# A change to a kernel

A Trainium2 kernel in raw Bass. Each change is traced through the code before it is run; then its result is given, and at the end why.

## The inputs

From the reference program:

~~~python
D_MODEL = 1024
BATCH = 1
SEQ = 512
DEPTH = 2
HEAD_DIM = 64
FOX_HEADS = 6
DIFF_HEADS = 4
DIFF_QK_DIM = 32
DIFF_V_DIM = 64
DSA_HEADS = 6
DSA_KV_DIM = 64
IDX_HEADS = 4
IDX_DIM = 64
DSA_TOPK = 256
ROPE_THETA = 500000.0
ROPE_FRACTION = 4
Q_BLOCK = 128
NORM_EPS = 1e-6
FFN_HIDDEN = -(-8 * D_MODEL // (3 * 256)) * 256
MIX_WIDTH = FOX_HEADS * HEAD_DIM + DIFF_HEADS * DIFF_V_DIM + DSA_HEADS * HEAD_DIM
SPLIT_SIZES = (
    FOX_HEADS * HEAD_DIM,
    FOX_HEADS * HEAD_DIM,
    FOX_HEADS * HEAD_DIM,
    FOX_HEADS,
    DIFF_HEADS * 2 * DIFF_QK_DIM,
    DIFF_HEADS * 2 * DIFF_QK_DIM,
    DIFF_HEADS * DIFF_V_DIM,
    DSA_HEADS * HEAD_DIM,
    DSA_KV_DIM,
    DSA_KV_DIM,
    IDX_HEADS * IDX_DIM,
    IDX_DIM,
    IDX_HEADS,
)
IN_WIDTH = sum(SPLIT_SIZES)
GRID_W = 64
CTX_LEN = 256
ROPE_THETA_2 = 10000.0
A_HEADS = 8
A_KV_HEADS = 2
A_WINDOW = 128
A_BLOCK = 128
B_HEADS = 8
B_Q_LORA = 384
B_KV_LORA = 256
B_NOPE = 64
B_ROPE = 32
B_V = 64
B_BLOCK = 128
def setup_inputs(seed=0):
    out = dict(first_inputs(seed))
    for name, value in second_inputs(seed + 1).items():
        if name != "x":
            out[name + "_2"] = value
    return out
def setup_inputs(seed=0):
    import zlib
    import numpy as np
    out = dict(_drawn_inputs(seed))
    spreads = {}
    factors = {'attn_norm': 4.018,
     'fox_qn': 8.0,
     'fox_kn': 8.0,
     'diff_qn': 8.0,
     'diff_kn': 8.0,
     'diff_lk1': 4.837,
     'diff_lq2': 2.741,
     'diff_subln': 8.0,
     'dsa_qn': 8.0,
     'dsa_kn': 8.0,
     'ffn_norm': 4.813,
     'ctx_2': 3.185,
     'ada_b_2': 8.0,
     'norm_g_2': 8.0,
     'a_sink_2': 8.0,
     'b_q_norm_g_2': 8.0,
     'b_w_uq_2': 5.306,
     'b_kv_norm_g_2': 8.0,
     'c_rpb_2': 8.0}
    for name, (base, spread) in spreads.items():
        noise = np.random.default_rng([zlib.crc32(name.encode()), seed]).standard_normal(out[name].shape)
        drawn = base * np.exp(spread * noise) if base else spread * noise
        out[name] = __import__('jax').numpy.asarray(drawn.astype(out[name].dtype))
    for name, factor in factors.items():
        out[name] = (out[name] * factor).astype(out[name].dtype)
    return out
~~~

## The kernel

This version passes the check below. Parts that the changes do not touch are left out, as marked.

~~~python
from contextlib import ExitStack
import numpy as np
import concourse.bass as bass
from concourse import mybir
F32 = mybir.dt.float32
F32R = mybir.dt.float32r
ALU = mybir.AluOpType
ACT = mybir.ActivationFunctionType
AX = mybir.AxisListType
ds = bass.ds
P = 128
DM = 1024
KD = DM // P
S = 512
CTX = 256
DEPTH = 2
# ... lines 17 to 32 left out
FFN = 2816
KF = FFN // P
# ... lines 35 to 40 left out
CH = 16
ROWS = [("fox_qn", 64), ("fox_kn", 64), ("diff_qn", 32), ("diff_kn", 32), ("dsa_qn", 64), ("dsa_kn", 64),
# ... lines 43 to 58 left out
CONST_W = _n
# ... lines 60 to 74 left out
    put("colmask", np.tile(np.where(ok[::-1], 0, NEG), (2, 1)))
# ... lines 76 to 97 left out
    def add(self, counts, times=1):
        for k, v in counts.items():
            self[k] = self[k] + v * times
    def at(self, counts, i):
        b = Base(self)
        for k, v in counts.items():
            b[k] = self[k] + i * v
        return b
class Chain:
    def __init__(self, sem):
        self.sem, self.n = sem, 1
# ... lines 109 to 114 left out
def build_program(nc, I, consts, out):
    ctx = ExitStack()
    with ctx:
        BASE, END = 16512, 229344
        off = [BASE]
        def at(name, shape, dt, offset):
            size = int(np.prod(shape[1:])) * 4
            assert offset + size <= END, (name, offset + size)
            return nc.alloc_sbuf_tensor_at(name, shape, dt, offset=offset)
# ... lines 124 to 151 left out
        R = X0 + KD * S * 4
# ... lines 153 to 194 left out
        act_hi = at("act_hi", [P, KF, S], F32R, R + 32768)
        act_lo = at("act_lo", [P, KF, S], F32R, R + 32768 + 45056)
# ... lines 197 to 228 left out
        q_c = at("q_c", [P, KD, S], F32, B1)
        k_c = at("k_c", [P, KD, ALL], F32, B1 + 16384)
# ... lines 231 to 236 stand in the diff
        gate_row = at("gate_row", [P, DM], F32, R)
        final_row = at("final_row", [P, DM], F32, R + 4096)
# ... lines 239 to 279 left out
        masked_dram = nc.dram_tensor("masked_scratch", [CH // 2, P, 2, 14, 64], F32).ap()
        sems = {}
        def semaphore(name):
            sems[name] = ctx.enter_context(nc.semaphore(name))
            return sems[name]
        class Signals:
            pass
        sig = Signals()
        sig.x_loaded = semaphore("x_loaded")
        sig.x_half0 = semaphore("x_half0")
        sig.x_half1 = semaphore("x_half1")
        sig.consts = semaphore("consts")
        sig.pad_done = semaphore("pad_done")
        sig.pad_store = semaphore("pad_store")
        sig.out_stored = semaphore("out_stored")
        sig.out_scaled = semaphore("out_scaled")
        sig.w_high_done = semaphore("w_high_done")
        sig.w_low_done = semaphore("w_low_done")
        sig.w_used = semaphore("w_used")
        sig.bank_done = semaphore("bank_done")
        sig.evac_act = semaphore("evac_act")
        sig.evac_vec = semaphore("evac_vec")
        sig.sq_ready = semaphore("sq_ready")
        sig.sq_added = semaphore("sq_added")
        sig.ctx_copied = semaphore("ctx_copied")
        sig.gate_scaled = semaphore("gate_scaled")
        sig.silu_scaled = semaphore("silu_scaled")
        sig.sum_step = semaphore("sum_step")
        sig.root_ready = semaphore("root_ready")
        sig.inv_ready = semaphore("inv_ready")
        sig.full_ready = semaphore("full_ready")
        sig.part_high = semaphore("part_high")
        sig.part_low = semaphore("part_low")
        sig.ctx_part = semaphore("ctx_part")
        sig.staged_ready = semaphore("staged_ready")
        sig.qk_bank = semaphore("qk_bank")
        sig.qk_ready = semaphore("qk_ready")
        sig.scores_ready = semaphore("scores_ready")
        sig.max_ready = semaphore("max_ready")
        sig.probs_ready = semaphore("probs_ready")
        sig.probs_turned = semaphore("probs_turned")
        sig.turned_ready = semaphore("turned_ready")
        sig.turned_second = semaphore("turned_second")
        sig.sum_inverse = semaphore("sum_inverse")
        sig.o_ready = semaphore("o_ready")
        sig.o_done = semaphore("o_done")
        sig.eps_ready = semaphore("eps_ready")
        sig.parts_squared = semaphore("parts_squared")
        sig.parts_summed = semaphore("parts_summed")
        sig.parts_rooted = semaphore("parts_rooted")
        sig.parts_ready = semaphore("parts_ready")
        sig.gate_signed = semaphore("gate_signed")
        sig.gate_logs = semaphore("gate_logs")
        sig.gate_ready = semaphore("gate_ready")
        sig.gates_summed = semaphore("gates_summed")
        sig.gate_copied = semaphore("gate_copied")
        sig.gate_low = semaphore("gate_low")
        sig.idx_rotated = semaphore("idx_rotated")
        sig.z_store0 = semaphore("z_store0")
        sig.z_store1 = semaphore("z_store1")
        sig.z_load0 = semaphore("z_load0")
        sig.silu_ready = semaphore("silu_ready")
# ... lines 342 to 348 stand in the diff
        sig.mod_ready = semaphore("mod_ready")
        sig.side_landed = semaphore("side_landed")
        sig.ada_landed0 = semaphore("ada_landed0")
        sig.ada_landed1 = semaphore("ada_landed1")
        sig.ada_half = semaphore("ada_half")
        sig.ada_added = semaphore("ada_added")
        sig.ada_done = semaphore("ada_done")
        sig.ada_taken = semaphore("ada_taken")
        sig.cond_ready = semaphore("cond_ready")
        sig.x_turned = semaphore("x_turned")
        sig.w_gated = semaphore("w_gated")
        sig.gate_stored = semaphore("gate_stored")
        sig.gate_landed = semaphore("gate_landed")
        sig.x_copied = semaphore("x_copied")
        sig.idx_staged = semaphore("idx_staged")
        sig.idx_turned = semaphore("idx_turned")
        sig.idx_copied = semaphore("idx_copied")
        sig.idx_scores = semaphore("idx_scores")
        sig.idx_relu = semaphore("idx_relu")
        sig.idx_used = semaphore("idx_used")
        sig.combined = semaphore("combined")
        sig.inverse_wide = semaphore("inverse_wide")
        sig.qk_high = semaphore("qk_high")
        sig.wide_ready = semaphore("wide_ready")
        sig.o_scaled = semaphore("o_scaled")
        sig.fold_ready = semaphore("fold_ready")
        sig.fold_taken = semaphore("fold_taken")
        sig.pair_squared = semaphore("pair_squared")
        sig.pair_summed = semaphore("pair_summed")
        sig.pair_rooted = semaphore("pair_rooted")
        sig.pair_inverse = semaphore("pair_inverse")
        sig.pair_wide = semaphore("pair_wide")
        sig.pair_done = semaphore("pair_done")
        sig.keep_ready = semaphore("keep_ready")
        sig.half_scored = semaphore("half_scored")
        sig.sink_ready = semaphore("sink_ready")
        sig.sink_exp = semaphore("sink_exp")
        sig.rope_staged = semaphore("rope_staged")
        sig.keys_staged = semaphore("keys_staged")
        sig.pair_staged = semaphore("pair_staged")
        names = list(sems)
        landed = [ctx.enter_context(nc.semaphore(f"w_landed{i}")) for i in range(2)]
        vec_chain, act_chain, pool_chain, pe_chain, sp_chain = (
            ctx.enter_context(nc.semaphore(n)) for n in ("vec_steps", "act_steps", "pool_steps", "pe_steps", "sp_steps"))
# ... lines 393 to 395 left out
        def cst(name):
            lo, hi = CONST_AT[name]
            return con[:, lo:hi]
# ... lines 399 to 421 left out
        def claim(e, bank):
            if bank in bank_free:
                name, value = bank_free[bank]
                e.wait_ge(sems[name], value)
# ... lines 426 to 436 left out
        class Stage:
            counts = {}
            paced = 0
            chase = False
            aside = False
            joined = False
# ... lines 443 to 446 left out
        class Product(Stage):
            ring = 8
            def __init__(self, mode, src, groups, kts, width, hi, lo, evac, tokens=S, k_at=0, paced=0, joined=False):
# ... lines 450 to 454 left out
                self.all_banks = self.tiles * (2 if self.spill else 1)
# ... lines 456 to 462 stand in the diff
                self.per.update(evac.counts(self))
                self.counts = {k: v * groups for k, v in self.per.items()}
                if self.pieces % 2 == 0:
                    self.per["pair"] = self.pieces // 2
                self.counts["pair"] = self.pieces * groups // 2
# ... lines 468 to 472 left out
            def order(self):
# ... lines 474 to 495 left out
            def sync(self, e, B, L, ch):
                for b, i, odd in self.each(B):
                    at_k = 0
                    for j, nk in enumerate(self.kts):
                        if self.held and i == 0 and j == 1:
                            e.wait_ge(sig.scores_ready, B["scores_ready"])
# ... lines 502 to 509 stand in the diff
                        cut(e, B, j + odd, self.kts[j] * self.columns(i))
# ... lines 511 to 517 left out
            def scalar(self, e, B, L, ch):
                for b, i, odd in self.each(B):
                    self.cuts(e, b, i, odd, cut_high)
                    self.evac.scalar(e, b, L, self, i, ch)
# ... lines 522 to 525 left out
            def beside(self, e, B, L, i, j, n):
                pass
            def tensor(self, e, B, L, ch):
# ... lines 529 to 531 left out
                for b, i, odd in self.each(B):
                    k0, width = self.k_at, self.columns(i)
                    for j, nk in enumerate(self.kts):
# ... lines 535 to 537 left out
                        first, last = j == 0, j == self.pieces - 1
# ... lines 539 to 609 left out
            def __init__(self, c, heads, width, at_, gains, turn):
                self.c, self.heads, self.width, self.at, self.gains, self.turn = c, heads, width, at_, gains, turn
# ... lines 612 to 624 left out
            def __init__(self, hi, lo, norm):
                super().__init__("tok", None, len(IN_GROUPS), [4, 4], 512, hi, lo, RowsOut(self.target), paced=KD)
                self.norm, self.early = norm, 1
                n = len(self.parts)
                self.counts.update({"sum_step": 1, "root_ready": 1, "inv_ready": 1, "side_landed": 16 * 4,
                                    "parts_squared": n, "parts_summed": n, "parts_rooted": n, "parts_ready": n,
                                    "gate_signed": 1, "gate_logs": 1, "gate_ready": 1, "gates_summed": 1, "gate_copied": 1, "gate_low": 1,
                                    "idx_rotated": 1, "idx_staged": 1, "idx_turned": 3, "idx_copied": 3, "idx_scores": 6, "idx_relu": 12,
                                    "idx_used": 12})
# ... lines 634 to 908 left out
            def scalar(self, e, B, L, st, i, ch):
                pass
# ... lines 911 to 917 left out
            def __init__(self, dst, scale=1.0, view=lambda a: a):
                self.dst, self.scale, self.view = dst, scale, view
# ... lines 920 to 937 left out
            def scalar(self, e, B, L, st, i, ch):
                self.share(e, B, L, st, i, 0)
# ... lines 940 to 942 left out
            def __init__(self, dst):
                super().__init__(lambda i, m, t0: dst(i, m))
            def scalar(self, e, B, L, st, i, ch):
                e.wait_ge(sig.inv_ready, B["inv_ready"] + 1)
                self.share(e, B, L, st, i, 0)
# ... lines 948 to 962 left out
            def __init__(self, gate=None, follow=None):
                self.gate, self.follow = gate, follow
# ... lines 965 to 987 left out
            def __init__(self, k0, buf):
                self.k0, self.buf = k0, buf
            def counts(self, st):
                return {"evac_act": st.all_banks, "z_store0": 16 * (st.tiles // 2), "z_store1": 16 * (st.tiles // 2)}
# ... lines 992 to 1007 left out
            def __init__(self, k0):
                self.k0 = k0
                g = VEC_AT["b_q_norm_g_2"]
                self.gain = lambda c: cols[:, g + c:g + c + 1]
# ... lines 1012 to 1050 left out
            def gpsimd(self, e, B, L, ch):
                for b, i, odd in self.each(B):
                    self.evac.gpsimd(e, b, L, self, i, ch)
        class InvertedOut(CopyOut):
            def __init__(self, group, dst, view=lambda a: a):
                super().__init__(dst, view=view)
                self.group = group
# ... lines 1058 to 1064 left out
            def __init__(self, *args, **kw):
                super().__init__(*args, **kw)
                self.counts.update({"sum_step": 1, "root_ready": 1, "inv_ready": 1})
# ... lines 1068 to 1098 left out
            def __init__(self, *args, **kw):
                super().__init__(*args, **kw)
                self.counts["side_landed"] = 16 * self.pieces
# ... lines 1102 to 1109 left out
        class GateUp(Product):
            ring = 7
            late = ("bank_done", "gate_scaled", "silu_ready", "silu_scaled", "prod_ready", "part_high", "part_low", "sum_step", "root_ready", "inv_ready")
            def __init__(self, hi, lo, evac, norm):
                super().__init__("feat", None, FFG, [4, 4], 512, hi, lo, evac, paced=KD)
                self.norm, self.early = norm, 1
                self.per["bank_done"] = 2
                self.counts["bank_done"] = 2 * FFG
                self.counts.update({"sum_step": 1, "root_ready": 1, "inv_ready": 1})
                self.ada = Modulation()
                self.counts.update(self.ada.counts)
# ... lines 1121 to 1129 left out
            def scalar(self, e, B, L, ch):
                for b, i, odd in self.each(B):
                    if i == 0:
                        self.norm.root_wide(e, b)
                    self.cuts(e, b, i, odd, cut_high)
                    self.evac.scalar(e, b, L, self, i, ch)
# ... lines 1136 to 1150 left out
            def gpsimd(self, e, B, L, ch):
                for b, i, odd in self.each(B):
                    self.evac.gpsimd(e, b, L, self, i, ch)
# ... lines 1154 to 1179 left out
        class GatedOut(Evac):
# ... lines 1181 to 1189 left out
            def scalar(self, e, B, L, st, i, ch):
                for m in range(2):
                    e.wait_ge(sig.gate_scaled, B["gate_scaled"] + m + 1)
                    e.activation(gated[:, m, :], gated[:, m, :], ACT.Silu).then_inc(sig.silu_ready, 1)
                for m in range(2):
                    e.wait_ge(sig.prod_ready, B["prod_ready"] + m + 1)
                    e.activation(act_hi[:, i * 2 + m, :], gated[:, m, :], ACT.Copy).then_inc(sig.part_high, 1)
            def gpsimd(self, e, B, L, st, i, ch):
                for m in range(2):
                    e.wait_ge(sig.silu_ready, B["silu_ready"] + m + 1)
                    e.tensor_tensor(gated[:, m, :], gated[:, m, :], inv_wide[:], ALU.mult).then_inc(sig.silu_scaled, 1)
            def gates(self, e, B, st, i):
                for m in range(2):
                    self.need(e, B, st, m)
                    e.wait_ge(sig.part_low, B["part_low"])
                    e.tensor_tensor(gated[:, m, :], ps[:, st.bank(i, m), :], inv_wide[:], ALU.mult).then_inc(sig.gate_scaled, 1)
            def products(self, e, B, st, i):
# ... lines 1207 to 1210 left out
                for m in range(2):
                    e.wait_ge(sig.part_high, B["part_high"] + m + 1)
# ... lines 1213 to 1219 stand in the diff
                self.tiles, self.spill, self.tokens, self.width, self.all_banks = KD, False, S, DM, KD
                self.paced = paced
                self.pieces, self.next_size, self.groups, self.first_bank = len(kts), 2048, 1, 0
                self.counts = {"piece": self.pieces, "pair": self.pieces // 2, "w_high_done": self.pieces,
                               "w_low_done": self.pieces, "w_used": self.pieces, "bank_done": KD - 1}
# ... lines 1225 to 1233 left out
            def all_cuts(self, e, B, cut):
                for j in range(1 + self.early, self.pieces):
                    cut(e, B, j, self.kts[j] * DM)
                if self.next_size:
                    cut(e, B, self.pieces, self.next_size)
            def scalar(self, e, B, L, ch):
                for j in range(1 + self.early, self.pieces):
                    cut_high(e, B, j, self.kts[j] * DM)
                    if self.guest and j == 4:
# ... lines 1243 to 1252 stand in the diff
                for j, nk in enumerate(self.kts):
                    need_piece(e, B, j)
                    wh = w_high[j % 2][:, 0:nk * DM].rearrange("p (k c) -> p k c", k=nk)
                    wl = w_low[j % 2][:, 0:nk * DM].rearrange("p (k c) -> p k c", k=nk)
                    first, last = j == 0, j == self.pieces - 1
                    for m in range(KD):
# ... lines 1259 to 1262 left out
                        for kk in range(nk):
                            if self.paced and m == 0:
                                e.wait_ge(sig.part_low, B["part_low"] - self.paced + k + kk + 1)
                            mm = three(e, ps[:, bank, :], wh[:, kk, m * P:(m + 1) * P], wl[:, kk, m * P:(m + 1) * P],
                                       self.hi[:, k + kk, :], self.lo[:, k + kk, :], "w", first and kk == 0, last and kk == nk - 1)
                        if last:
                            release(bank, B, self.evac.taken(self, m))
                            if m < KD - 1:
# ... lines 1271 to 1276 stand in the diff
            def __init__(self, L, name, squares_, size, opens=False):
                self.opens = opens
                self.gain = lambda k: cols[:, VEC_AT[name] + L * KD + k:VEC_AT[name] + L * KD + k + 1]
                self.squares_, self.size = squares_, size
                self.counts = {"part_high": KD, "part_low": KD, "sq_ready": KD, "sq_added": KD - 1}
# ... lines 1282 to 1297 left out
            def cut_chunk(self, e, B, k):
                e.wait_ge(sig.part_high, B["part_high"] + k + 1)
                e.scalar_tensor_tensor(out=h1_lo[:, k, :], in0=x_t[:, k, :], scalar=self.gain(k), in1=h1_hi[:, k, :].bitcast(F32),
                                       op0=ALU.mult, op1=ALU.subtract).then_inc(sig.part_low, 1)
            def cut_piece(self, e, B):
                cut_low(e, B, 1, self.size)
            def gpsimd(self, e, B, L, ch):
                for k in range(1, KD):
                    e.wait_ge(sig.sq_ready, B["sq_ready"] + k + 1)
                    if k > 1:
                        e.wait_ge(sig.sq_added, B["sq_added"] + k - 1)
                    e.tensor_tensor(square_sum[:], square_sum[:], self.squares_[:, k % 2, :], ALU.add).then_inc(sig.sq_added, 1)
# ... lines 1310 to 1337 left out
        class Split(Stage):
            def __init__(self, src, hi, lo, reverse=False, first=0, cut=None):
                turn = (lambda a: backwards(a)) if reverse else (lambda a: a)
                self.src = lambda k: turn(src[:, k, :])
                self.hi, self.lo = ((lambda k, a=a: a[:, k, :].rearrange("p (r c) -> p r c", c=64) if reverse else a[:, k, :]) for a in (hi, lo))
                self.first, self.cut = first, cut
                self.counts = {"part_high": KD - first, "part_low": KD - first}
            def scalar(self, e, B, L, ch):
                for k in range(self.first, KD):
                    e.activation(self.hi(k), self.src(k), ACT.Copy).then_inc(sig.part_high, 1)
                    if self.cut and k == self.first:
                        cut_high(e, B, 1, self.cut)
# ... lines 1350 to 1355 left out
        class Parts:
            def __init__(self, early, late):
                self.early, self.late = early, late
# ... lines 1359 to 1365 left out
        class WideUnit:
            def __init__(self, kind, group, head, chunk, t0, tiles, q, k, value, q_low=None, k_low=None):
                self.q_low, self.k_low = q_low, k_low
                self.kind, self.group, self.head, self.chunk, self.t0, self.tiles = kind, group, head, chunk, t0, tiles
                self.q, self.k, self.value = q, k, value
                self.cols = len(tiles) * P
        class WidePairs(Stage):
            ORDER = (("H0", 0), ("T1", 0), ("T1", 1), ("H0", 1), ("T1", 2), ("H1", 0), ("H0", 2), ("H1", 1), ("T0", 0), ("H1", 2), ("T0", 1), ("T0", 2))
            def __init__(self, units, turns, first_turn, prologue, o_all, vector_banks, grid=False, lows=()):
# ... lines 1375 to 1391 left out
                N, U = len(self.steps), len(units)
# ... lines 1393 to 1559 left out
            def scalar(self, e, B, L, ch):
                def copy_turned(i, bank):
                    _, g, dst, _, rows_, n, _, kind = self.turns[i]
                    e.wait_ge(sig.qk_bank, B["qk_bank"] + i + 1)
                    if i >= self.prologue and g >= 2:
                        last = max(s for s in range(self.N) if self.unit(s).group == g - 2)
# ... lines 1566 to 1600 left out
                def sink_exp(u):
                    a, b = self.col[self.first[u]], self.col[self.final[u] + 1]
                    e.wait_ge(sig.sink_ready, B["sink_ready"] + u + 1)
                    e.activation(sink_part[:, a:b], sink_part[:, a:b], ACT.Exp).then_inc(sig.sink_exp, 1)
# ... lines 1605 to 1607 left out
                def load_z(u):
                    x = self.units[u]
                    if u:
                        e.wait_ge(sig.wide_ready, B["wide_ready"] + (u if self.grid else u - u % 2))
                    e.dma_start(self.spread(u)[1], z_dram[:, x.chunk, x.t0:x.t0 + x.cols]).then_inc(sig.z_load0, 16)
                def load_bias(p):
                    e.dma_start(bias2[p % 2][:, :, 1:15, :], masked_dram[p]).then_inc(sems[f"bias_load{p % 2}"], 16)
                for i in range(self.prologue):
                    copy_turned(i, i)
                for par in range(2):
                    e.wait_ge(sems[f"z_store{par}"], B[f"z_store{par}"])
                load_z(0)
# ... lines 1620 to 1626 stand in the diff
                        copy_probs(s)
                    for i in self.mid.get(s, [])[:1]:
# ... lines 1629 to 1653 left out
            def vector(self, e, B, L, ch):
# ... lines 1655 to 1676 left out
                def grid_max(s, m):
                    (u, js), b = self.steps[s], self.base(s)
                    j = js[0]
                    if j == 0 and m == 0 and u:
# ... lines 1681 to 1687 stand in the diff
                    c = slice(2 * s + m, 2 * s + m + 1)
                    alone(e)
                    ch.step(e.tensor_tensor_reduce(a, a, bias, 1.0, seed2[:, c], ALU.add, ALU.max, max2[:, c]))
                    ch.wait(e)
                    e.tensor_scalar(neg_max2[:, c], max2[:, c], -1.0, None, ALU.mult).then_inc(sig.max_ready, 1)
                def sink_in(u):
# ... lines 1694 to 1696 left out
                    e.tensor_tensor(view(sink_part), view(neg_max2), bc(sink[:, x.head:x.head + 2].unsqueeze(1), [P, len(x.tiles), 2]),
                                    ALU.add).then_inc(sig.sink_ready, 1)
                def invert(u):
                    a, b = self.col[self.first[u]], self.col[self.final[u] + 1]
                    e.wait_ge(sig.probs_ready, B["probs_ready"] + 2 * self.final[u] + 2)
                    if self.units[u].kind == "window":
                        e.wait_ge(sig.sink_exp, B["sink_exp"] + u + 1)
# ... lines 1704 to 1710 left out
                    e.tensor_copy(dst, bc(sums_inv2[:, a:b].unsqueeze(2), [P, b - a, 64])).then_inc(sig.staged_ready, 1)
# ... lines 1712 to 1727 left out
                def low_part(k):
                    e.wait_ge(sig.part_high, B["part_high"] + k + 1)
                    e.tensor_tensor(o2_early_lo[:, k, :], o_all2[:, k, :], o2_hi[:, k, :].bitcast(F32), ALU.subtract).then_inc(sig.part_low, 1)
                def gate_wide(u):
                    x = self.units[u]
                    e.wait_ge(sig.inverse_wide, B["inverse_wide"] + u + 1)
                    e.wait_ge(sig.z_load0, B["z_load0"] + 16 * (u + 1 if self.grid else u + 2 - u % 2))
                    if u > 1 or (u and self.grid):
                        e.wait_ge(sig.o_scaled, B["o_scaled"] + (u if self.grid else u - 1))
# ... lines 1737 to 1740 left out
                    e.tensor_tensor(w, i, z, ALU.mult).then_inc(sig.wide_ready, 1)
                if not self.grid:
                    for kv in range(2):
                        key = qkv_a[:, :, 512 + 64 * kv:576 + 64 * kv]
                        e.tensor_copy(key_stage[kv][:].rearrange("p t (c w) -> p t c w", c=2),
                                      bc(key.unsqueeze(2), [P, NA, 2, 64])).then_inc(sig.keys_staged, 1)
                for i in range(self.prologue):
                    low_turned(i, i)
                def grid_iteration(s):
                    if s == self.N:
# ... lines 1751 to 1760 stand in the diff
                    if s - 1 in self.cut_at:
                        p, c = self.cut_at[s - 1]
# ... lines 1763 to 1784 left out
            def gpsimd(self, e, B, L, ch):
                if not self.grid:
                    e.tensor_copy(kvx[:, :, :, 128:160], bc(k_rope.unsqueeze(2), [P, NA, BH, 32])).then_inc(sig.rope_staged, 1)
                for u, x in enumerate(self.units):
                    e.wait_ge(sig.wide_ready, B["wide_ready"] + u + 1)
                    e.wait_ge(sig.o_done, B["o_done"] + u + 1)
                    e.tensor_tensor(self.o_all[:, x.chunk, x.t0:x.t0 + x.cols], o_raw2[:, 0:x.cols], self.spread(u)[0], ALU.mult).then_inc(sig.o_scaled, 1)
# ... lines 1792 to 1803 left out
        class PairAhead(Stage):
            counts = {"qk_high": 2, "qk_ready": 2}
            aside = joined = True
            def scalar(self, e, B, L, ch):
                e.wait_ge(sig.evac_act, B["evac_act"])
                e.wait_ge(sig.evac_vec, B["evac_vec"])
                for par in range(2):
                    e.wait_ge(sems[f"z_store{par}"], B[f"z_store{par}"])
                for c in range(2):
                    pair_high(e, 0, c)
# ... lines 1814 to 1842 stand in the diff
        for name, w in VEC_ROWS:
            VEC_AT[name] = n
            n += w
        FIRST, LOADS = 3 + len(VEC_ROWS), 1 + len(ROWS) + 1
        class Start(Stage):
# ... lines 1848 to 1851 left out
            def __init__(self, follow):
                self.follow = follow
            def sync(self, e, B, L, ch):
                first = layers[0][1]
                for half in range(2):
                    src = I["x"][0][:, 512 * half:512 * half + 512].rearrange("(t p) d -> p t d", p=P)
                    e.dma_start(x_rows[:, 0:NT, 512 * half:512 * half + 512], src).then_inc(sems[f"x_half{half}"], 16)
                    first.load(e, B, 0, 0, half)
                e.dma_start(con[:, P:], consts[:, P:]).then_inc(sig.consts, 16)
                for name, w in ROWS:
                    lo, hi = ROW_AT[name]
                    src = bass.AP(I[name].tensor, 0, [[0, P], [w, DEPTH], [1, w]])
                    e.dma_start(rows[:, :, lo:hi], src).then_inc(sig.consts, 16)
                e.dma_start(sink[:], bass.AP(I["a_sink_2"].tensor, 0, [[0, P], [1, 8]])).then_inc(sig.consts, 16)
            def gpsimd(self, e, B, L, ch):
                e.memset(pad_rows[:], 0.0).then_inc(sig.pool_prep, 1)
                e.memset(ones[:], 1.0).then_inc(sig.pool_prep, 1)
                e.wait_ge(sig.pool_prep, B["pool_prep"] + 2)
                e.dma_start(pad_rows[:, 0:15, 48:79], I["c_rpb_2"][0]).then_inc(sig.pad_done, 16)
                e.wait_ge(sig.pad_done, B["pad_done"] + 16)
                e.dma_start(pad_dram, pad_rows[:]).then_inc(sig.pad_store, 16)
                e.wait_ge(sig.pad_store, B["pad_store"] + 16)
# ... lines 1874 to 1886 left out
            def vector(self, e, B, L, ch):
                follow = Base(B)
# ... lines 1889 to 1907 left out
                ch.step(e.tensor_copy(band_r[:, 0:P], cst("before")))
# ... lines 1909 to 1945 left out
            def __init__(self, kind, group, n, chunk, row0, width, value):
                self.kind, self.group, self.n, self.chunk = kind, group, n, chunk
                self.row0, self.width, self.value = row0, width, value
            def rows(self, m):
                return slice(self.row0 + m * self.width, self.row0 + (m + 1) * self.width)
        class CausalPairs(Stage):
# ... lines 1952 to 1954 left out
            def __init__(self):
# ... lines 1956 to 1970 left out
                N, U = len(self.steps), len(self.units)
# ... lines 1972 to 2287 left out
            def __init__(self, l, sum_bank, wide_banks, context=None):
                self.l, self.sum_bank, self.wide_banks, self.context = l, sum_bank, wide_banks, context
                self.halves = [(x_t, S, 0, 0), (xc_t, CTX, S, 1)]
                self.summed = self.halves[:1] if context else self.halves
                self.nv = len(self.summed)
                self.counts = {"sq_ready": self.nv * KD, "sq_added": self.nv * (KD - 1), "sum_step": 1, "root_ready": 1, "inv_ready": 1,
                               "staged_ready": 2, "inverse_wide": 2, "full_ready": KD, "part_high": KD, "part_low": KD}
# ... lines 2295 to 2398 left out
            def __init__(self, parts, tmp):
                self.parts, self.tmp = parts, tmp
# ... lines 2401 to 2415 left out
        class GateIn(Stage):
            aside = joined = True
            def sync(self, e, B, L, ch):
                e.wait_ge(sig.gate_stored, B["gate_stored"] + 16)
                e.wait_ge(sig.evac_vec, B["evac_vec"])
                e.dma_start(gate_first[:], across(gate_dram)).then_inc(sig.gate_landed, 16)
        class RowsProduct(WideProduct):
            PIECES = 4
            def __init__(self, src, hi, lo):
                self.src, self.hi, self.lo = src, hi, lo
                self.pieces, self.next_size, self.groups, self.first_bank = self.PIECES, 0, 1, 0
                self.paced, self.all_banks, self.first_size = KD, 2 * NT, 2 * DM
                self.counts = {"piece": self.pieces, "pair": self.pieces // 2, "w_high_done": self.pieces,
                               "w_low_done": self.pieces, "w_used": self.pieces - 1}
# ... lines 2430 to 2481 left out
            def tensor(self, e, B, L, ch):
# ... lines 2483 to 2490 left out
                for j in range(self.pieces):
# ... lines 2492 to 2494 left out
                    last = j == self.pieces - 1
                    for bank in range(2 * NT):
                        t, h = bank // 2, bank % 2
                        half, tokens = slice(512 * h, 512 * h + 512), slice(t * P, (t + 1) * P)
                        for kk in range(2):
                            k = 2 * j + kk
                            if bank == 0:
                                e.wait_ge(sig.part_low, B["part_low"] - KD + k + 1)
# ... lines 2503 to 2511 left out
        def down_rows(L, k, nk):
# ... lines 2513 to 2518 left out
        gains = [(Gained(L, "attn_norm", gated, 2048, L == 0), Gained(L, "ffn_norm", ffn_squares, 2048)) for L in range(DEPTH)]
        context = ContextIn()
        mod_norms = [ModNorm(0, 6, (7, 0), context), ModNorm(1, 0, (1, 2))]
        def layer_one(L):
            attention, ffn = gains[L]
            last = L == DEPTH - 1
            return [
                attention, InProduct(h1_hi, h1_lo, attention), CausalPairs(),
                Split(o_all1, o1_hi, o1_lo, first=3, cut=2 * DM),
# ... lines 2528 to 2534 stand in the diff
            stages[1].first_bank, stages[-1].first_bank = (1 if stages is layers[0] else 2), 2
        layers[-1][-1].guest = context
        def from_in(mode, c0, width, evac, w="ab_in_w_2", kind=Product, **kw):
            return kind(mode, lambda L, g, k0, nk: by_k(I[w][0], k0, nk, ds(g * width + c0, width)), kw.pop("groups", 1), [4, 4],
                           width, h2_hi, h2_lo, evac, **kw)
        pad_windows = bass.AP(pad_dram.tensor, 0, [[2048, CH], [1, 64], [128, 16], [1, 64]])
        def bias_source(h, half):
            return pad_windows[ds(h, 1), :, 1 - half:15 - half, :].rearrange("h u r c -> (h u) r c")
        def window_mla_units():
# ... lines 2544 to 2567 left out
            beside = [qkv_r[:, :, a:a + 256].rearrange("p b (m c) -> p m b c", m=2) for a in (0, 256)]
# ... lines 2569 to 2589 left out
        def grid_units():
            units, first_turn = [], []
            whole = [(t, 0, NT, None) for t in range(NT)]
            for p in range(CH // 2):
# ... lines 2594 to 2600 left out
                units.append(WideUnit("grid", p, 2 * p, p, 0, whole, q, k, value, q_low, k_low))
            return units, [], first_turn, 0
# ... lines 2603 to 2609 stand in the diff
            from_in("tok", QA, 512, CopyOut(lambda i, m, t0: qkv_a[:, m, 0:512], HD ** -0.5), tokens=ALL, paced=KD),
            KeysIn("tok", None, 1, [4, 4], 288, h2_hi, h2_lo, CopyOut(lambda i, m, t0: qkv_a[:, m, 512:800]), tokens=ALL, joined=True),
# ... lines 2612 to 2626 left out
            Product("feat", lambda L, g, k0, nk: by_k(I["ab_out_w_2"][0], k0, nk, ds(g * 512, 512)), 2, [4, 4], 512, o2_hi, Parts(o2_early_lo, o2_lo),
                    AddOut(0, follow=mod_norms[1]), tokens=ALL, paced=KD),
# ... lines 2629 to 2635 stand in the diff
            PairAhead(),
            from_in("tok", 2 * DM, 512, CopyOut(lambda i, m, t0: v_c[:, m, ds(i * 512, 512)]), w="c_in_w_2", groups=2, tokens=ALL, joined=True),
            grid,
# ... lines 2639 to 2642 left out
        block_two[block_two.index(window_mla) + 2].guards = ((6, "o_done"), (7, "wide_ready"))
        for a, b in zip(block_two, block_two[1:]):
            if isinstance(a, ModNorm):
                b.first_bank, b.early = (1, 3)[a.l], 1
# ... lines 2647 to 2654 stand in the diff
            a.next_size = b.first_size
            if b.joined:
# ... lines 2657 to 2660 left out
        def enter(e, B, before, but=()):
            for n in sorted({n for s in before for n, v in s.counts.items() if v and n not in STREAM + but}):
                e.wait_ge(sems[n], B[n])
        def run(e, engine, ch, barrier=True):
            for n in SIGNALS[engine]:
                e.sem_inc(sems[n], HEAD_START if n in PIPELINED else 1)
# ... lines 2667 to 2669 left out
            def play(e, B, L, stages, before):
                for s in stages:
                    f, used = METHODS[engine](s)
                    if used:
                        if barrier and before and not s.joined:
                            paced = engine == "tensor" and s.paced > 0
# ... lines 2676 to 2685 left out
                    if not s.aside:
                        before = [s]
# ... lines 2688 to 2697 left out
                   "vector": method("vector", lambda s: s.vector), "tensor": method("tensor", lambda s: s.tensor),
                   "gpsimd": method("gpsimd", lambda s: s.gpsimd)}
# ... lines 2700 to 2708 stand in the diff
                       "x_turned", "idx_turned", "idx_scores", "inverse_wide", "pair_summed", "pair_wide", "half_scored"],
            "gpsimd": ["sq_added", "silu_scaled", "staged_ready", "bias_masked", "pool_prep", "o_scaled", "pair_squared", "pair_staged", "rope_staged", "fold_taken"],
# ... lines 2711 to 2734 left out
def kernel(**inputs):
# ... lines 2736 to 2744 left out
    consts = nc.dram_tensor("tables", (P, CONST_W), F32, kind="ExternalInput").ap()
# ... lines 2746 to 2749 left out
~~~

## The check

Each version is built for the chip and then run in the instruction-level simulator with its race detector on. The run must end, and the outputs must be finite and agree with the reference within bounds. A version can fail by a data race, a semaphore race, a deadlock, NaN or inf, wrong values, a read of memory that it has not written, or a refusal by the build. The simulator fills memory that was never written with NaN and refuses most reads of bytes that still belong to an earlier tile. The race detector takes semaphore waits and drains, with what follows from them, as order. Queue order serves between TensorE's matmuls and transposes, except in the row-tile case below; on another engine it does not order a compute instruction's write after an earlier compute instruction's read, whatever the distance. It also counts as data races, when nothing orders them, two engines on one PSUM bank and 32-partition quadrant, reads included; two matmuls from different row tiles of one tiling mode into one bank and quadrant; and two Pool instructions in which different Q7 cores both read or both write the same 16 partitions, the cores being counted from each operand's start partition. A wait on an engine's compute instruction covers its earlier compute instructions. Most reads of SBUF or PSUM bytes last written under another tensor's name are refused, padding included.

## Change 1, to the kernel above

~~~diff
--- before.py
+++ after.py
@@ -231,6 +231,7 @@
         v_c = at("v_c", [P, NA, DM], F32, B1 + 40960)
         zc_out = at("zc_out", [P, 2, S], F32, B1 + 65536)
         bias2 = [at(f"bias2_{i}", [P, 2, 16, 64], F32, (R, R2 + 16384)[i]) for i in range(2)]
+        mask_tables = [at(f"mask_table{i}", [P, 2, 14, 64], F32, R + 7168 * i) for i in range(4)]
         oc_hi = at("oc_hi", [P, KD, S], F32R, B1)
         oc_lo = at("oc_lo", [P, KD, S], F32R, B1 + 16384)
         gate_first = at("gate_first", [P, DM], F32, B1 + 68352 + 1920)
@@ -342,7 +343,8 @@
         sig.prod_ready = semaphore("prod_ready")
         sig.bias_load0 = semaphore("bias_load0")
         sig.bias_load1 = semaphore("bias_load1")
-        sig.bias_raw = semaphore("bias_raw")
+        sig.bias_raw0 = semaphore("bias_raw0")
+        sig.bias_raw1 = semaphore("bias_raw1")
         sig.bias_masked = semaphore("bias_masked")
         sig.bias_stored = semaphore("bias_stored")
         sig.pool_prep = semaphore("pool_prep")
@@ -456,7 +458,6 @@
                 self.pieces = len(kts)
                 self.next_size, self.first_size, self.first_bank = 2048, kts[0] * width, 0
                 self.early, self.warm, self.held, self.guards = 0, 0, False, ()
-                self.masks, self.slot = None, 0
                 self.gates_next = False
                 self.per = {"piece": self.pieces, "pair": 0, "w_high_done": self.pieces, "w_low_done": self.pieces,
                             "w_used": self.pieces, "bank_done": self.all_banks - 1}
@@ -502,8 +503,6 @@
                             e.wait_ge(sig.z_load0, B["z_load0"])
                         load_piece(e, b, j + odd, self.src(L, i, at_k, nk), nk, self.width)
                         at_k += nk
-                        if self.masks:
-                            self.masks.beside_load(e, B, self.slot + i * self.pieces + j)
             def cuts(self, e, B, i, odd, cut):
                 for j in range(1, self.pieces):
                     if not (i == 0 and j <= self.early):
@@ -1213,7 +1212,7 @@
                     e.tensor_tensor(act_lo[:, i * 2 + m, :], gated[:, m, :], act_hi[:, i * 2 + m, :].bitcast(F32),
                                     ALU.subtract).then_inc(sig.part_low, 1)
         class WideProduct(Product):
-            guest = None
+            guest = masks = None
             def __init__(self, src, kts, hi, lo, evac, paced=0, early=0, guards=()):
                 self.early, self.guards = early, guards
                 self.mode, self.src, self.kts, self.hi, self.lo, self.evac = "feat", src, kts, hi, lo, evac
@@ -1243,10 +1242,14 @@
                         self.guest.load(e)
                     if self.guest and j == 8:
                         self.guest.rows(e, B, ch)
+                    if self.masks:
+                        self.masks.beside(e, B, j)
                 if self.next_size:
                     cut_high(e, B, self.pieces, self.next_size)
             def vector(self, e, B, L, ch):
                 self.all_cuts(e, B, cut_low)
+                if self.masks:
+                    self.masks.stored(e, B)
                 self.evac.vector(e, B, L, self, 0, ch)
             def tensor(self, e, B, L, ch):
                 k = 0
@@ -1271,6 +1274,13 @@
                                 mm.then_inc(sig.bank_done, 1)
                     mm.then_inc(sig.w_used, 1)
                     k = k + nk
+        class MaskingProduct(WideProduct):
+            def __init__(self, *args, **kw):
+                super().__init__(*args, **kw)
+                self.masks = MaskedBias()
+                self.counts.update(MaskedBias.counts)
+            def gpsimd(self, e, B, L, ch):
+                self.masks.mask(e, B)
         class Gained(Stage):
             chase = True
             late = ("sq_ready", "sq_added", "part_high", "part_low")
@@ -1620,7 +1630,6 @@
                 if not self.grid:
                     load_z(1)
                 if self.grid:
-                    e.wait_ge(sig.bias_stored, B["bias_stored"])
                     load_bias(1)
                 for s in range(-1, self.N + 1):
                     if 0 <= s < self.N and self.rest[s]:
@@ -1681,7 +1690,7 @@
                         name = f"bias_load{u % 2}"
                         e.wait_ge(sems[name], B[name] + 16 * (u // 2 + u % 2))
                     elif j == 0 and m == 0:
-                        e.wait_ge(sig.bias_masked, B["bias_masked"])
+                        e.wait_ge(sig.bias_load0, B["bias_load0"])
                     ch.wait(e)
                     a = flat[:, b + 1024 * m:b + 1024 * m + 512]
                     bias = bias2[u % 2][:, m, 7 - 2 * j:15 - 2 * j, :].rearrange("p r c -> p (r c)")
@@ -1751,10 +1760,10 @@
                         gate_piece(e, {n: B[n] for n in ("gate_landed", "pair")}, 1, gate_row, 3)
                     if s + 1 < self.N:
                         context_max(s + 1)
-                        grid_max(s + 1, 0)
                     if 0 <= s < self.N:
                         copy_probs(s)
                     if s + 1 < self.N:
+                        grid_max(s + 1, 0)
                         grid_max(s + 1, 1)
                     if s in self.ends:
                         invert(self.ends[s])
@@ -1814,29 +1823,34 @@
             def vector(self, e, B, L, ch):
                 for c in range(2):
                     pair_low(e, B, 0, c, c + 1)
-        class MaskedBias(Stage):
-            counts = {"bias_raw": 64 * (CH // 2), "bias_masked": CH // 2, "bias_stored": 16 * (CH // 2 - 1)}
-            aside = joined = True
-            order = (1, 2, 3, 4, 5, 6, 7, 0)
-            table = bias2[0][:, :, 1:15, :]
-            def gpsimd(self, e, B, L, ch):
-                mask = cst("colmask").unsqueeze(1).unsqueeze(1).to_broadcast([P, 2, 14, 64])
-                for n in range(len(self.order)):
-                    e.wait_ge(sig.bias_raw, B["bias_raw"] + 64 * (n + 1))
-                    e.tensor_tensor(self.table, self.table, mask, ALU.add).then_inc(sig.bias_masked, 1)
-            def beside_load(self, e, B, n):
-                before = lambda name: B[name] - self.counts[name]
-                if n == 0:
-                    e.wait_ge(sig.part_low, B["part_low"])
-                elif n < len(self.order):
-                    e.wait_ge(sig.bias_masked, before("bias_masked") + n)
-                    e.dma_start(masked_dram[self.order[n - 1]], self.table).then_inc(sig.bias_stored, 16)
-                    e.wait_ge(sig.bias_stored, before("bias_stored") + 16 * n)
-                if n < len(self.order):
+        class MaskedBias:
+            PAIRS = CH // 2
+            LOADS, STORES = {2: (0, 1), 3: (2, 3), 6: (4, 5), 7: (6, 7)}, {4: (0, 1), 5: (2, 3), 8: (4, 5), 9: (6, 7)}
+            counts = {"bias_raw0": 32 * PAIRS, "bias_raw1": 32 * PAIRS, "bias_masked": PAIRS, "bias_stored": 16 * PAIRS}
+            def beside(self, e, B, j):
+                for n in self.LOADS.get(j, ()):
+                    if n >= 4:
+                        e.wait_ge(sig.bias_stored, B["bias_stored"] + 64)
                     for m in range(2):
                         for half in range(2):
-                            e.dma_start(bias2[0][64 * half:64 * half + 64, m, 1:15, :],
-                                        bias_source(2 * self.order[n] + m, half)).then_inc(sig.bias_raw, 16)
+                            e.dma_start(mask_tables[n % 4][64 * half:64 * half + 64, m, :, :], bias_source(2 * n + m, half)).then_inc(sems[f"bias_raw{n // 2 % 2}"], 16)
+                for n in self.STORES.get(j, ()):
+                    e.wait_ge(sig.bias_masked, B["bias_masked"] + n + 1)
+                    e.dma_start(masked_dram[n], mask_tables[n % 4][:]).then_inc(sig.bias_stored, 16)
+            def mask(self, e, B):
+                mask = cst("colmask").unsqueeze(1).unsqueeze(1).to_broadcast([P, 2, 14, 64])
+                for n in range(self.PAIRS):
+                    name = f"bias_raw{n // 2 % 2}"
+                    e.wait_ge(sems[name], B[name] + 128 * (n // 4 + 1))
+                    table = mask_tables[n % 4][:]
+                    e.tensor_tensor(table, table, mask, ALU.add).then_inc(sig.bias_masked, 1)
+            def stored(self, e, B):
+                e.wait_ge(sig.bias_stored, B["bias_stored"] + 16 * self.PAIRS)
+        class BiasAhead(Stage):
+            counts = {"bias_load0": 16}
+            aside = True
+            def scalar(self, e, B, L, ch):
+                e.dma_start(bias2[0][:, :, 1:15, :], masked_dram[0]).then_inc(sig.bias_load0, 16)
         VEC_ROWS = [("attn_norm", 16), ("ffn_norm", 16), ("norm_g_2", 16), ("final_g_2", 8), ("b_q_norm_g_2", 3),
                     ("b_kv_norm_g_2", 2), ("c_2", 8), ("c_ctx_2", 8), ("ada_b_2", 48)]
         VEC_AT, n = {}, 0
@@ -2528,7 +2542,7 @@
                 WideProduct(lambda L, k, nk: by_k(I["w_out"], k, nk, slice(0, DM), L), [2] * 4, Parts(o1_early_hi, o1_hi),
                             Parts(o1_early_lo, o1_lo), AddOut(follow=ffn), paced=KD, early=1, guards=((6, "o_done"), (7, "wide_ready"))),
                 ffn, GateUp(h1_hi, h1_lo, GatedOut(), ffn),
-                WideProduct(down_rows, [1] * 2 + [2] * 10, act_hi, act_lo, AddOut(follow=mod_norms[0] if last else gains[L + 1][0]), paced=KF),
+                (WideProduct if last else MaskingProduct)(down_rows, [1] * 2 + [2] * 10, act_hi, act_lo, AddOut(follow=mod_norms[0] if last else gains[L + 1][0]), paced=KF),
             ]
         layers = [layer_one(L) for L in range(DEPTH)]
         for stages in layers:
@@ -2603,7 +2617,6 @@
         pairs_, lows = window_mla_units()
         window_mla = WidePairs(*pairs_, o_all2, {"window": 1, "mla": 2}, lows=lows)
         grid = WidePairs(*grid_units(), o_all3, {"grid": 1}, grid=True)
-        masked_bias = MaskedBias()
         block_two = [
             context, ModGain(),
             mod_norms[0],
@@ -2629,7 +2642,7 @@
             GateOut(),
             mod_norms[1],
             from_in("feat", 3 * DM, 512, SiluOut(0, zc_out), w="c_in_w_2", groups=2, paced=KD),
-            masked_bias, GateIn(),
+            BiasAhead(), GateIn(),
             from_in("feat", 0, 512, CopyOut(lambda i, m, t0: q_c[:, i * 4 + m, :].rearrange("p (r c) -> p r c", c=64), HD ** -0.5, view=backwards),
                     w="c_in_w_2", groups=2, joined=True),
             from_in("feat", DM, 512, CopyOut(lambda i, m, t0: k_c[:, i * 4 + m, t0:(S if t0 == 0 else ALL)]), w="c_in_w_2", groups=2, tokens=ALL, joined=True),
@@ -2647,8 +2660,6 @@
                 b.warm = 14
             if isinstance(b, QueriesUp):
                 b.warm = 9
-        for n, s in enumerate(block_two[block_two.index(masked_bias) + 2:block_two.index(grid) - 1]):
-            s.masks, s.slot = masked_bias, 4 * n
         start = Start(gains[0][0])
         products = [s for stages in layers + [block_two] for s in stages if isinstance(s, Product)]
         for a, b in zip(products, products[1:]):
@@ -2700,9 +2711,9 @@
         PIPELINED = ("qk_bank", "scores_ready", "max_ready", "probs_ready", "probs_turned", "turned_ready", "o_ready", "o_done")
         HEAD_START = 16
         SIGNALS = {
-            "sync": ["consts", "x_half0", "x_half1", "side_landed", "ada_landed0", "ada_landed1", "out_stored", "gate_stored", "gate_landed", "bias_raw", "bias_stored"],
+            "sync": ["consts", "x_half0", "x_half1", "side_landed", "ada_landed0", "ada_landed1", "out_stored", "gate_stored", "gate_landed"],
             "scalar": ["x_loaded", "out_scaled", "turned_second", "o_done", "sq_ready", "root_ready", "part_high", "qk_ready", "qk_high", "probs_ready", "parts_squared", "parts_rooted", "gate_logs", "gate_copied", "z_store0",
-                       "z_store1", "silu_ready", "cond_ready", "idx_copied", "idx_relu", "evac_act", "ctx_part", "ctx_copied", "wide_ready", "fold_ready", "pair_rooted", "sink_exp"],
+                       "z_store1", "silu_ready", "cond_ready", "idx_copied", "idx_relu", "evac_act", "ctx_part", "ctx_copied", "wide_ready", "fold_ready", "pair_rooted", "sink_exp", "bias_raw0", "bias_raw1", "bias_stored"],
             "vector": ["eps_ready", "parts_summed", "parts_ready", "gate_signed", "gate_ready", "gate_low", "idx_rotated", "idx_staged", "ada_taken", "ada_half", "ada_added", "inv_ready", "full_ready", "part_low", "gate_scaled", "max_ready", "turned_ready", "sum_inverse",
                        "prod_ready", "x_copied", "w_gated", "mod_ready", "idx_used", "combined", "evac_vec", "keys_staged", "pair_inverse", "pair_done", "keep_ready", "sink_ready"],
             "tensor": ["ada_done", "bank_done", "sum_step", "qk_bank", "scores_ready", "probs_turned", "o_ready", "gates_summed",
~~~

### Trace

1. Hunks in order.
   - `mask_tables`: four [P,2,14,64] F32 tensors at `R + 7168*i`.
   - `bias_raw` becomes `bias_raw0` and `bias_raw1`.
   - `Product` loses `masks`, `slot` and the sync `beside_load` call.
   - `WideProduct` gets `guest = masks = None`, `beside` in scalar and `stored` in vector.
   - `MaskingProduct` is new and has a gpsimd method.
   - Grid scalar drops the `bias_stored` wait before `load_bias(1)`. Grid vector waits `bias_load0` instead of `bias_masked`.
   - `grid_max(s + 1, 0)` moves after `copy_probs(s)`.
   - `MaskedBias` is rewritten and `BiasAhead` is new.
   - Layer 0's down product becomes `MaskingProduct`. The block-two list swaps `masked_bias` for `BiasAhead()`, and the slot loop goes.
   - `SIGNALS`: the two raw semaphores and `bias_stored` move from sync to scalar.

2. Space. One table holds 2*14*64*4 = 7168 bytes, and the fourth ends at R+28672. `act_hi` starts at R+32768, so the down product's operand is not touched. The range fits h1_hi and h1_lo of 16384 bytes each, but their addresses are in left-out lines.

3. Could a table load overwrite operands of GateUp? The first load is at j=2, after `cut_high(e, B, 2, ...)`. That cut reuses `w_high[0]`, so it has to follow `w_used` of down piece 0. The wait inside `cut_high` is left out, but two-slot reuse requires it. Down piece 0's matmuls are queued behind every GateUp matmul, and the Trainium skill's TensorE page says MATMULs complete in program order. Reads of h1 by TensorE are therefore finished.

4. Load counts. Each n issues 2*2 = 4 DMAs of 16, i.e. 64.
   - j=2 loads n=0,1, giving raw0 +128. j=3 loads n=2,3, giving raw1 +128.
   - j=6 loads n=4,5 on raw0 and reaches +256. j=7 loads n=6,7 on raw1 and reaches +256.
   - The declared count is 32*8 = 256 each.
   - Pool waits: n=0,1 on raw0+128; n=2,3 on raw1+128; n=4,5 on raw0+256; n=6,7 on raw1+256.
   
   Can a wait be met by a mixture of increments? The DMA page of the Trainium skill warns that DMAs sharing a semaphore may fill each other's count. Here each threshold is the full sum of what has been issued on that semaphore. The n=4 loads are issued only after stores 0..3 landed, and those follow Pool's wait at 128. No partial threshold exists.

5. Store counts. j=4 waits `bias_masked` +1 and +2 and stores n=0,1; j=5 waits +3 and +4 and stores n=2,3. At j=6 the wait is `B["bias_stored"] + 64`, with exactly four stores issued. Reloading tables 0..3 follows all of their reads. j=8 and j=9 store n=4..7, for a total of 128 = 16*8. There are 2+10 = 12 pieces and early is 0, so j runs 1..11 and every key is visited.

6. Deadlock inside the product? Scalar at j=4 needs Pool's two adds, which need only the raw0 loads issued at j=2. Scalar at j=9 needs adds 7 and 8, whose loads went out at j=7. Vector's `stored` wait comes after `all_cuts`, so all the low cuts TensorE needs have been issued. No circular wait appears.

7. Is reuse of the table bytes after the product ordered? Layer 1's `Gained` rewrites h1. Its input is `x_t`, updated by `self.evac.vector`, which follows `e.wait_ge(sig.bias_stored, B["bias_stored"] + 16 * self.PAIRS)`. Anything consuming the evacuated rows is behind all eight stores. The next names are written afresh before their reads.

8. Sources of the new work. `bias_source` reads `pad_dram`. The Start gpsimd code waits `pad_store` before its later signals, and scalar reaches layer 0's last stage through many gpsimd signals, such as `silu_scaled` by way of prod and part. `colmask` lies in `con`; the DMA is counted in `consts` in Start, and Pool has crossed stage barriers and vector-fed signals since then. The Start waits are partly left out.

9. Operands. The Pool add has only SBUF operands, all starting at partition 0, so each core stays on its own partitions. Each load writes a [64,14,64] half from a 14-row source slice. Two halves and two m values fill the whole table before the `[:]` store, under the table's own name. `masked_dram[n]` has the same shape.

10. `BiasAhead` writes `bias2[0][:, :, 1:15, :]`, bytes within R..R+8192. The old guard was sync's wait on `part_low`. The new stage is `aside` but not `joined`, so scalar enters on the counts of the SiluOut product, including `evac_act` and both `z_store` semaphores. The last bank came from matmuls paced by every `part_low`, so the old order is still implied. `gate_row` shares R, but its printed grid use is guarded by `if s == self.N:` context at the end, as before. Reading masked_dram[0] is ordered through vector's `stored` wait.

11. `bias_load0` arithmetic. `BiasAhead` declares 16, so grid's B already includes it. The u=0 wait is B; u=2 waits B+16, the first load_bias(0-parity) within grid; u=4 waits B+32. These agree with grid's own loads. Rows read are `7 - 2*j : 15 - 2*j` for j=0..3, i.e. 1..14, all loaded. The base of `bias_load0` is not in the printed SIGNALS rows, and its handling is in left-out lines that already served `bias_load0` and `z_load0`.

12. Removed waits. Sync no longer waits on masking. Its load_piece keeps its own waits, and `GateIn` keeps `gate_stored` and `evac_vec`. `load_bias(1)` needs masked_dram[1], which landed long before. Destination `bias2[1]` at R2+16384 used to be preceded by the `bias_stored` wait. Grid's stage barrier and the prior `z_store` waits remain.

13. Moved `grid_max(s + 1, 0)`. Does vector's `copy_probs(s)` need anything that follows max(s+1,0)? It needs transposes of step s. In ORDER, T1 pieces sit among H0 pieces and T0 comes last. Those transposes need exponentials of step s, whose maxima are already issued. A cycle would form if scalar had to exponentiate s+1 before s. Scalar's order is partly left out, so this stays open, though nothing printed forms the cycle. Chain waits still cover `context_max`, since the chain waits for its latest step.

14. Python-level check. `MaskedBias` is instantiated only in `layer_one`, after its definition. No printed use of `masked_bias`, `bias_raw` or `slot` remains. One more semaphore stays within the 256 on the core, of which some are reserved.

15. Weighing. Counts, buffer reuse and lifetimes close on printed lines, save where left-out lines are noted above. The riskiest new access is the load into `mask_tables` over former operand bytes, closed by piece-buffer reuse at j=2 on one side and by vector's `stored` wait on the other. Residual risk is a hang from the moved max or hidden overlap at R. The forecast is that the version should pass.

Verdict before the run: it passes the check (chance of passing: 80 in 100).

### Result

The version passed the check.

## Why change 1 passed

A near version failed with a semaphore race:

~~~text
SemaphoreRace: Pool (I-21809) waits for semaphore $157 bias_raw >= 129, which can be met by Activation (I-1489) (incremented it to 17), Activation (I-1490) (incremented it to 33), Activation (I-1491) (incremented it to 49), Activation (I-1492) (incremented it to 65), Activation (I-1493) (incremented it to 81), Activation (I-1494) (incremented it to 97), Activation (I-1495) (incremented it to 113), Activation (I-1496) (incremented it to 129) and also by Activation (I-1500) (incremented it to 145), Activation (I-1501) (incremented it to 161), Activation (I-1502) (incremented it to 177), Activation (I-1503) (incremented it to 193), Activation (I-1504) (incremented it to 209), Activation (I-1505 [cut]
~~~

From that version to this one (the hunks that bear on the fault; 4 others are left out):

~~~diff
--- before.py
+++ after.py
@@ -344,5 +344,6 @@
         sig.bias_load0 = semaphore("bias_load0")
         sig.bias_load1 = semaphore("bias_load1")
-        sig.bias_raw = semaphore("bias_raw")
+        sig.bias_raw0 = semaphore("bias_raw0")
+        sig.bias_raw1 = semaphore("bias_raw1")
         sig.bias_masked = semaphore("bias_masked")
         sig.bias_stored = semaphore("bias_stored")
@@ -1822,5 +1827,5 @@
             PAIRS = CH // 2
             LOADS, STORES = {2: (0, 1), 3: (2, 3), 6: (4, 5), 7: (6, 7)}, {4: (0, 1), 5: (2, 3), 8: (4, 5), 9: (6, 7)}
-            counts = {"bias_raw": 64 * PAIRS, "bias_masked": PAIRS, "bias_stored": 16 * PAIRS}
+            counts = {"bias_raw0": 32 * PAIRS, "bias_raw1": 32 * PAIRS, "bias_masked": PAIRS, "bias_stored": 16 * PAIRS}
             def beside(self, e, B, j):
                 for n in self.LOADS.get(j, ()):
@@ -1829,5 +1834,5 @@
                     for m in range(2):
                         for half in range(2):
-                            e.dma_start(mask_tables[n % 4][64 * half:64 * half + 64, m, :, :], bias_source(2 * n + m, half)).then_inc(sig.bias_raw, 16)
+                            e.dma_start(mask_tables[n % 4][64 * half:64 * half + 64, m, :, :], bias_source(2 * n + m, half)).then_inc(sems[f"bias_raw{n // 2 % 2}"], 16)
                 for n in self.STORES.get(j, ()):
                     e.wait_ge(sig.bias_masked, B["bias_masked"] + n + 1)
@@ -1836,5 +1841,6 @@
                 mask = cst("colmask").unsqueeze(1).unsqueeze(1).to_broadcast([P, 2, 14, 64])
                 for n in range(self.PAIRS):
-                    e.wait_ge(sig.bias_raw, B["bias_raw"] + 128 * (n // 2 + 1))
+                    name = f"bias_raw{n // 2 % 2}"
+                    e.wait_ge(sems[name], B[name] + 128 * (n // 4 + 1))
                     table = mask_tables[n % 4][:]
                     e.tensor_tensor(table, table, mask, ALU.add).then_inc(sig.bias_masked, 1)
@@ -2710,5 +2714,5 @@
             "sync": ["consts", "x_half0", "x_half1", "side_landed", "ada_landed0", "ada_landed1", "out_stored", "gate_stored", "gate_landed"],
             "scalar": ["x_loaded", "out_scaled", "turned_second", "o_done", "sq_ready", "root_ready", "part_high", "qk_ready", "qk_high", "probs_ready", "parts_squared", "parts_rooted", "gate_logs", "gate_copied", "z_store0",
-                       "z_store1", "silu_ready", "cond_ready", "idx_copied", "idx_relu", "evac_act", "ctx_part", "ctx_copied", "wide_ready", "fold_ready", "pair_rooted", "sink_exp", "bias_raw", "bias_stored"],
+                       "z_store1", "silu_ready", "cond_ready", "idx_copied", "idx_relu", "evac_act", "ctx_part", "ctx_copied", "wide_ready", "fold_ready", "pair_rooted", "sink_exp", "bias_raw0", "bias_raw1", "bias_stored"],
             "vector": ["eps_ready", "parts_summed", "parts_ready", "gate_signed", "gate_ready", "gate_low", "idx_rotated", "idx_staged", "ada_taken", "ada_half", "ada_added", "inv_ready", "full_ready", "part_low", "gate_scaled", "max_ready", "turned_ready", "sum_inverse",
                        "prod_ready", "x_copied", "w_gated", "mod_ready", "idx_used", "combined", "evac_vec", "keys_staged", "pair_inverse", "pair_done", "keep_ready", "sink_ready"],
~~~

The easiest break is Pool taking a partial load for a complete one. Scalar issues eight DMAs at `j=2` and eight more at `j=3`, with no wait on Pool between them.

In the near version all sixteen raised `bias_raw`. The base is 1, so the first eight take it to 129. The message says `bias_raw >= 129` can be met by I-1489 to I-1496, and also by I-1500 and later ones. Those are likely the `j=3` loads, and the wait likely that of `n=0` or `n=1`. The DMA page of the Trainium skill gives the same rule: increments of two DMAs in flight on one semaphore can fill each other's count.

Here `sems[f"bias_raw{n // 2 % 2}"]` sends n=0,1,4,5 to one semaphore and n=2,3,6,7 to the other. The next batch on either is issued after `e.wait_ge(sig.bias_stored, B["bias_stored"] + 64)`. That needs stores 0 to 3, which need Pool's first four adds, and so Pool's waits at base+128 have passed. At base+256 nothing further is issued on either semaphore. The same stores free the four tables for reloading. Vector's `self.masks.stored(e, B)` holds the evacuation until all eight stores have landed. The pass is in the simulator only; a chip is not run.

The trace in hindsight. The forecast was right. Step 4 decided it: it asked whether "a mixture of increments" can meet the wait and closed it with the 128 and 256 totals on each semaphore and the stores 0..3 wait. What the near version lacked was the split into two semaphores: its `j=3` loads raised the one that the wait at base+128 read. Step 13 stayed open; the pass settles that the moved `grid_max(s + 1, 0)` neither hangs nor races in the simulator. Steps 2, 3, 8 and 11 leaned on left-out lines: the h1 addresses, the wait in `cut_high`, part of Start, and the base of `bias_load0`. The pass shows no fault there in the simulator.

To carry over. When DMA batches are issued ahead of their consumer, check for each semaphore that the increments of the next batch on it are ordered after the wait on the previous batch, or after the increments which that wait counts. Matching totals alone do not show that.
